# A change to a kernel

A Trainium2 kernel in Tile. Each change is traced through the code before it is run; then its result is given, and at the end why.

## The inputs

From the reference program:

~~~python
D_MODEL = 2048
BATCH = 1
SEQ = 256
DEPTH = 1
DEC_BATCH = 1
DEC_SEQ = 32
PAST_LEN = 128
CHUNK = 64
A_DK = 128
A_DV = 128
A_W = D_MODEL // 2
A_HEADS = A_W // A_DK
B_W = D_MODEL // 2
B_HEADDIM = 64
B_HEADS = B_W // B_HEADDIM
B_GROUPS = 2
B_DSTATE = 128
CONV_W = 4
B_CONV_DIM = B_W + 2 * B_GROUPS * B_DSTATE
C_W = D_MODEL // 2
C_GROUPS = 4
CMLP_CHUNK = 128
N_BRANCH = 3
D_FF = 4 * D_MODEL
IN_SIZES = (A_W, A_W, A_W, A_W, B_W, B_CONV_DIM, B_HEADS, C_W, C_W, N_BRANCH * D_MODEL)
IN_TOTAL = 4 * A_W + B_W + B_CONV_DIM + B_HEADS + 2 * C_W + N_BRANCH * D_MODEL
NORM_EPS = 1e-6
LB_FLOOR = 1e-30
kernel_name = 'hybrid_hgrn2_ssd_gmlp_stream_step'
~~~

The reference program's inputs, by name, type and shape:

~~~text
x_prompt: float32 [1, 256, 2048]
x_sample: float32 [1, 32, 2048]
state_hgrn: float32 [1, 1, 8, 128, 128]
state_ssm: float32 [1, 1, 16, 64, 128]
state_conv: float32 [1, 1, 3, 1536]
c_prompt: float32 [1, 2048]
c_sample: float32 [1, 2048]
norm1_g: float32 [1, 2048]
norm2_g: float32 [1, 2048]
w_mod: float32 [1, 2048, 12288]
b_mod: float32 [1, 12288]
w_in: float32 [1, 2048, 14864]
hgrn_lb: float32 [1, 1024]
hgrn_onorm_g: float32 [1, 1024]
ssm_conv_w: float32 [1, 4, 1536]
ssm_conv_b: float32 [1, 1536]
ssm_dt_bias: float32 [1, 16]
ssm_a_log: float32 [1, 16]
ssm_d: float32 [1, 16]
ssm_onorm_g: float32 [1, 1024]
cmlp_ln_g: float32 [1, 1024]
cmlp_ln_b: float32 [1, 1024]
cmlp_ws: float32 [1, 4, 128, 128]
cmlp_bs: float32 [1, 4, 128]
w_branch: float32 [1, 3072, 2048]
w_out: float32 [1, 2048, 2048]
w_up: float32 [1, 2048, 8192]
w_down: float32 [1, 8192, 2048]
final_g: float32 [2048]
~~~

## The kernel

This version passes the check below.

~~~python
from contextlib import ExitStack
from itertools import chain
import concourse.bass as bass
import concourse.tile as tile
from concourse import mybir
from concourse.masks import make_identity
from concourse._compat import with_exitstack
F32 = mybir.dt.float32
F32R = mybir.dt.float32r
U8 = mybir.dt.uint8
AF = mybir.ActivationFunctionType
ALU = mybir.AluOpType
PSUM = bass.MemoryType.PSUM
P = 128
D = 2048
NB = D // P
SEQ, DEC = 256, 32
T = SEQ + DEC
TX = T + 2
CH = ((0, 128), (128, 128), (256, 32))
SEGS = ((0, SEQ, 0), (SEQ, DEC, 1))
AH = 8
BH, BP, BG = 16, 64, 2
CVB = 12
DFF = 8192
EPS = 1e-6
LN2_50 = 34.657359027997264
COL_Q, COL_F, COL_I, COL_G = 0, 1024, 2048, 3072
COL_Z, COL_XBC, COL_DT = 4096, 5120, 6656
COL_U, COL_V, COL_GATE = 6672, 7696, 8720
@with_exitstack
def tile_step(ctx, tc, io, outs):
    nc = tc.nc
    V, S, G, TE = nc.vector, nc.scalar, nc.gpsimd, nc.tensor
    const = ctx.enter_context(tc.tile_pool(name="const", bufs=1))
    wpool = ctx.enter_context(tc.tile_pool(name="wpool", bufs=3))
    hpool = ctx.enter_context(tc.tile_pool(name="hpool", bufs=3 * NB))
    pmain = ctx.enter_context(tc.tile_pool(name="pmain", bufs=4, space=PSUM))
    paux = ctx.enter_context(tc.tile_pool(name="paux", bufs=2, space=PSUM))
    PRIO = 2500
    MTAG = ("raw", 5)
    MOD_VE = (3, 5)
    MOD_PARTS = (2, 4, 3, 5)
    RA, RB, RC, RD = 0.33, 0.33, 0.15, 0.67
    MODR = 1.5
    RAW, WHI, WLO = 5, 3, 3
    EVB = 6
    EVP = 1500
    uid = [0]
    def nm(s):
        uid[0] += 1
        return f"{s}_{uid[0]}"
    def aux():
        return paux.tile([P, 512], F32, tag="aux", name=nm("aux"))
    mctx = ctx.enter_context(ExitStack())
    mconst = mctx.enter_context(tc.tile_pool(name="mconst", bufs=1))
    blk = mctx.enter_context(tc.tile_pool(name="blk", bufs=34))
    tmp = mctx.enter_context(tc.tile_pool(name="tmp", bufs=10))
    sml = mctx.enter_context(tc.tile_pool(name="sml", bufs=2))
    def bt(name, n=T):
        return blk.tile([P, n], F32, tag="blk", name=nm(name))
    def ht(name, dt=F32R):
        return hpool.tile([P, TX], dt, tag="h", name=nm(name))
    def tt(name, n=T):
        return tmp.tile([P, n], F32, tag="tmp", name=nm(name), padded_shape=[P, 296])
    def et(name):
        return tmp.tile([P, T], F32, tag="ev", name=nm(name), padded_shape=[P, 296], bufs=EVB)
    def t3(name):
        return blk.tile([P, 3, P], F32, tag="t3", name=nm(name), bufs=12)
    def t1(name):
        return sml.tile([P, P], F32, tag="t1", name=nm(name), bufs=6)
    ident = const.tile([P, P], F32, name="ident")
    make_identity(nc, ident)
    ones = const.tile([P, P], F32, name="ones")
    G.memset(ones, 1.0)
    eps_c = const.tile([P, 1], F32, name="eps_c")
    G.memset(eps_c, EPS)
    triu = const.tile([P, P], F32, name="triu")
    G.affine_select(out=triu, in_=ones, pattern=[[1, P]], compare_op=ALU.is_ge,
                    fill=0.0, base=0, channel_multiplier=-1)
    rst = const.tile([P, TX], F32, name="rst")
    G.memset(rst, 1.0)
    for c0, _ in CH:
        G.memset(rst[:, c0:c0 + 1], 0.0)
    selm = const.tile([P, 2], F32, name="selm")
    V.tensor_copy(out=selm, in_=ident[:, 0:2])
    for q in range(1, 4):
        V.tensor_add(out=selm, in0=selm, in1=ident[:, 32 * q:32 * q + 2])
    lv_masks = {}
    def level_mask(pool, L):
        m = t1("lvm")
        if L == 1:
            V.tensor_copy(out=m, in_=ident)
        else:
            h = L // 2
            n = P // L
            G.memset(m, 1.0)
            if n > 1:
                G.affine_select(out=m, in_=m, pattern=[[-L, n], [0, L]], compare_op=ALU.is_ge,
                                fill=0.0, base=0, channel_multiplier=1)
            G.affine_select(out=m, in_=m, pattern=[[L, n], [0, L]] if n > 1 else [[0, L]], compare_op=ALU.is_ge,
                            fill=0.0, base=h - 1, channel_multiplier=-1)
            G.affine_select(out=m, in_=m, pattern=[[0, n], [1, L]] if n > 1 else [[1, L]], compare_op=ALU.is_ge,
                            fill=0.0, base=-h, channel_multiplier=0)
        mu = pool.tile([P, P], U8, name=f"lvm{L}")
        V.tensor_copy(out=mu, in_=m)
        lv_masks[L] = mu
    crow = t1("crow")[0:32]
    with tc.high_priority(offset=2 * PRIO):
        nc.sync.dma_start(out=crow[0:16], in_=io["c_prompt"].rearrange("o (k p) -> (o k) p", p=P))
        nc.sync.dma_start(out=crow[16:32], in_=io["c_sample"].rearrange("o (k p) -> (o k) p", p=P))
    cT = const.tile([P, NB, 32], F32, name="cT")
    V.memset(cT, 0.0)
    with tc.high_priority(offset=2 * PRIO):
        ps = aux()
        TE.transpose(ps[:, 0:32], crow, ident[0:32, 0:32])
        S.activation(out=cT[:, :, 0:2].rearrange("p k s -> p s k"),
                     in_=ps[:, 0:32].rearrange("p (s k) -> p s k", s=2), func=AF.Silu)
    ones2 = const.tile([P, 2, 32], F32, name="ones2")
    G.memset(ones2, 0.0)
    for s in range(2):
        G.memset(ones2[:, s, s:s + 1], 1.0)
    xrow = {}
    def load_x(engines, small):
        for i in range(6):
            w = min(3, NB - 3 * i) * P
            for c, (t0, n) in enumerate(CH[:2]):
                xrow[c, i] = t3("xt").rearrange("p a b -> p (a b)")[:, 0:w]
                engines[i // 3].dma_start(out=xrow[c, i], in_=io["x_prompt"][0, t0:t0 + n, i * 3 * P:i * 3 * P + w])
        for i in range(8):
            xrow[2, i] = small("xs", 2 * P)[0:DEC]
            G.dma_start(out=xrow[2, i], in_=io["x_sample"][0, :, i * 2 * P:(i + 1) * 2 * P])
    def transpose_x(j):
        ps = aux()
        for c, (t0, n) in enumerate(CH):
            i, k = divmod(j, 2 if c == 2 else 3)
            TE.transpose(ps[:, t0:t0 + n], xrow[c, i][:, k * P:(k + 1) * P], ident[0:n, 0:n])
        return ps
    with tc.high_priority(offset=2 * PRIO):
        load_x((S, nc.sync), bt)
    off = {}
    lists = ([("b_mod", 96), ("norm1_g", 16), ("norm2_g", 16)],
             [("hgrn_lb", 8), ("hgrn_onorm_g", 8), ("ssm_conv_w", 48), ("ssm_conv_b", 12), ("ssm_onorm_g", 8),
              ("cmlp_ln_g", 8), ("cmlp_ln_b", 8), ("final_g", 16)])
    pcols = []
    def load_params(i):
        tot = sum(n for _, n in lists[i])
        rows = t1("prow")[0:tot]
        r = 0
        for name, n in lists[i]:
            ap = io[name]
            if name == "ssm_conv_w":
                src = ap.rearrange("o j (k p) -> (o j k) p", p=P)
            elif name == "final_g":
                src = ap.rearrange("(k p) -> k p", p=P)
            else:
                src = ap.rearrange("o (k p) -> (o k) p", p=P)
            if i:
                G.dma_start(out=rows[r:r + n], in_=src)
            else:
                with tc.high_priority(offset=2 * PRIO):
                    nc.sync.dma_start(out=rows[r:r + n], in_=src)
            off[name] = (i, r)
            r += n
        cols = const.tile([P, tot], F32, name=f"pcol{i}")
        ps = aux()
        TE.transpose(ps[:, 0:tot], rows, ident[0:tot, 0:tot])
        V.tensor_copy(out=cols, in_=ps[:, 0:tot])
        pcols.append(cols)
    load_params(0)
    def par(name, j, n=1):
        i, r = off[name]
        return pcols[i][:, r + j:r + j + n]
    mod = const.tile([P, 6 * NB, 2], F32, name="mod")
    wm = io["w_mod"][0].rearrange("(k p) n -> p k n", p=P)
    def mod_stream(units):
        for u, (c0, w) in enumerate(units):
            ps = paux.tile([P, 512], F32, tag="modps", name=nm("modps"), bufs=2)
            nk = 1024 // w
            for q in range(NB // nk):
                with tc.high_priority(offset=PRIO):
                    raw = wpool.tile([P, nk, w], F32, tag="raw", name=nm("raw"), bufs=RAW)
                    nc.sync.dma_start(out=raw, in_=wm[:, nk * q:nk * (q + 1), c0:c0 + w])
                for i in range(nk):
                    k = nk * q + i
                    cg = k % 4
                    TE.matmul(ps[32 * cg:32 * cg + 32, 0:w], cT[:, k, :], raw[:, i, :],
                              start=k < 4, stop=k >= 12)
                if q == NB // nk - 1:
                    with tc.high_priority(offset=PRIO):
                        sb = wpool.tile([P, 512], F32, tag="modsb", name=nm("modsb"), bufs=1)
                        S.copy(out=sb[:, 0:w], in_=ps[:, 0:w])
                    mod_tail.append((c0 // P, w // P, ps, sb))
                if q == 1:
                    mod_flush()
                yield
        mod_flush()
    def mod_part_ve(part):
        for u in range(4):
            c0 = part * D + u * 512
            acc = [wpool.tile([P, 512], F32, tag="macc", name=nm("macc"), bufs=2) for _ in range(2)]
            for q in range(8):
                with tc.high_priority(offset=PRIO):
                    raw = wpool.tile([P, 2, 512], F32, tag=MTAG[0], name=nm("mraw"), bufs=MTAG[1])
                    nc.sync.dma_start(out=raw, in_=wm[:, 2 * q:2 * q + 2, c0:c0 + 512])
                for i in range(2):
                    for s in range(2):
                        cs = cT[:, 2 * q + i, s:s + 1]
                        if q == 0 and i == 0:
                            V.tensor_scalar_mul(out=acc[s], in0=raw[:, i], scalar1=cs)
                        else:
                            V.scalar_tensor_tensor(out=acc[s], in0=raw[:, i], scalar=cs, in1=acc[s],
                                                   op0=ALU.mult, op1=ALU.add)
                if q == 1:
                    mod_flush()
                yield
            ps = paux.tile([P, 512], F32, tag="modps", name=nm("modps"), bufs=2)
            mod_tail.append((part * NB + u * 4, 0, ps, acc))
        mod_flush()
    def mod_parts(parts):
        for part in parts:
            if part in MOD_VE:
                yield from mod_part_ve(part)
                continue
            for half in range(2):
                ps = paux.tile([P, 512], F32, tag="modps", name=nm("modps"), bufs=2)
                c0 = part * D + half * 1024
                for k in range(NB):
                    with tc.high_priority(offset=PRIO):
                        raw = wpool.tile([P, 1024], F32, tag=MTAG[0], name=nm("mraw"), bufs=MTAG[1])
                        nc.sync.dma_start(out=raw, in_=wm[:, k, c0:c0 + 1024])
                    for cg in range(4):
                        TE.matmul(ps[32 * cg:32 * cg + 32, 0:256], cT[:, k, :], raw[:, cg * 256:(cg + 1) * 256],
                                  start=k == 0, stop=k == NB - 1)
                    if k == 1:
                        mod_flush()
                    yield
                with tc.high_priority(offset=PRIO):
                    sb = wpool.tile([P, 256], F32, tag="modsb", name=nm("modsb"), bufs=1)
                    S.copy(out=sb, in_=ps[:, 0:256])
                mod_tail.append((part * NB + half * 8, 0, ps, sb))
        mod_flush()
    mod_tail = []
    def mod_flush():
        while mod_tail:
            j, n, ps, sb = mod_tail.pop()
            if n:
                for b in range(n):
                    TE.matmul(ps[:, 2 * b:2 * b + 2], sb[:, b * P:(b + 1) * P], selm, start=True, stop=True)
                V.tensor_tensor(out=mod[:, j:j + n, :],
                                in0=ps[:, 0:2 * n].rearrange("p (b s) -> p b s", s=2),
                                in1=par("b_mod", j, n).unsqueeze(2).to_broadcast([P, n, 2]), op=ALU.add)
            else:
                nb = 2
                if type(sb) is list:
                    nb = 1
                    acc, sb = sb, wpool.tile([P, 256], F32, tag="modsb", name=nm("modsb"), bufs=1)
                    for s in range(2):
                        for cg in range(4):
                            TE.matmul(ps[32 * cg:32 * cg + 32, 0:P], ones2[:, s], acc[s][:, cg * P:(cg + 1) * P],
                                      start=s == 0, stop=s == 1)
                    S.copy(out=sb[:, 0:P], in_=ps[:, 0:P])
                for b in range(nb):
                    TE.transpose(ps[:, b * P:(b + 1) * P], sb[:, b * P:(b + 1) * P], ident)
                v = ps[:, 0:nb * P].rearrange("p (b g r) -> p g b r", b=nb, r=32)
                m = mod[:, j:j + 4 * nb, :].rearrange("p (g b) s -> p g b s", b=nb)
                V.tensor_tensor(out=m, in0=v[:, :, :, 0:2], op=ALU.add,
                                in1=par("b_mod", j, 4 * nb).rearrange("p (g b) -> p g b", b=nb).unsqueeze(3)
                                .to_broadcast([P, 4, nb, 2]))
    KG = ((0, 2), (2, 2), (4, 2), (6, 2), (8, 4), (12, 4))
    boot = [(part * D + k0 * P, nk * P) for k0, nk in KG for part in (0, 1)]
    mods = chain(mod_stream(boot), mod_parts(MOD_PARTS))
    mod_count = [0]
    def mod_steps(n):
        for _ in range(n):
            next(mods, None)
            mod_count[0] += 1
    def mod_drain(last):
        todo = 4 * NB + 2 * NB * (MOD_PARTS.index(last) + 1) + 2
        while mod_count[0] < todo:
            mod_steps(1)
    def product(w2d, col0, ncols, ahi, alo, evac, row0=0, n=T):
        evac2 = lambda j0, pts: [evac(j0 + b, p) for b, p in enumerate(pts)]
        nk = len(ahi)
        wv = w2d[row0:row0 + nk * P, :].rearrange("(k p) n -> p k n", p=P)
        for c0 in range(0, ncols, 256):
            product_group(wv, col0 + c0, nk, ahi, alo, evac2, c0 // P, n)
    ticks, mod_rate = [0.0], [RA]
    def product_part(wv, cols, k0, nk, ahi, alo, accs, first):
        with tc.high_priority(offset=PRIO):
            raw = wpool.tile([P, nk, 1024 // nk], F32, tag="raw", name=nm("raw"), bufs=RAW)
            for n, c in enumerate(cols):
                nc.sync.dma_start(out=raw[:, :, n * 256:(n + 1) * 256], in_=wv[:, k0:k0 + nk, c:c + 256])
            whi, wlo = halves(raw)
        pts = [pmain.tile([P, T], F32, tag="mm", name=nm("mm")) for _ in accs]
        for b, pt in enumerate(pts):
            cs = slice(b * P, (b + 1) * P)
            for i in range(nk):
                k = k0 + i
                TE.matmul(pt, whi[:, i, cs], alo[k], start=i == 0, stop=False)
                TE.matmul(pt, whi[:, i, cs], ahi[k], start=False, stop=False)
                TE.matmul(pt, wlo[:, i, cs], ahi[k], start=False, stop=i == nk - 1)
        with tc.high_priority(offset=EVP):
            for acc, pt in zip(accs, pts):
                if first:
                    S.copy(out=acc, in_=pt)
                else:
                    V.tensor_add(out=acc, in0=acc, in1=pt)
    def halves(raw):
        whi = wpool.tile(list(raw.shape), F32R, tag="whi", name=nm("whi"), bufs=WHI)
        wlo = wpool.tile(list(raw.shape), F32R, tag="wlo", name=nm("wlo"), bufs=WLO)
        S.copy(out=whi, in_=raw)
        V.tensor_sub(out=wlo, in0=raw, in1=whi)
        return whi, wlo
    def weights(wv, col, q):
        with tc.high_priority(offset=PRIO):
            raw = wpool.tile([P, 4, 256], F32, tag="raw", name=nm("raw"), bufs=RAW)
            nc.sync.dma_start(out=raw, in_=wv[:, q:q + 4, col:col + 256])
            return halves(raw)
    def product_group(wv, col, nk, ahi, alo, evac, j0, n=T):
        pts = [pmain.tile([P, n], F32, tag="mm", name=nm("mm")) for _ in range(2)]
        for q in range(0, nk, 4):
            whi, wlo = weights(wv, col, q)
            for b in range(2):
                cs = slice(b * P, (b + 1) * P)
                for i in range(4):
                    k = q + i
                    TE.matmul(pts[b], whi[:, i, cs], alo[k], start=k == 0, stop=False)
                    TE.matmul(pts[b], whi[:, i, cs], ahi[k], start=False, stop=False)
                    TE.matmul(pts[b], wlo[:, i, cs], ahi[k], start=False, stop=k == nk - 1)
            ticks[0] += mod_rate[0]
            mod_steps(int(ticks[0]))
            ticks[0] %= 1
        with tc.high_priority(offset=EVP):
            evac(j0, pts)
    rsb = bt("rsb")
    st = sml.tile([P, 3, 10], F32, tag="xst", name="xst", bufs=1)
    V.memset(st, 0.0)
    with tc.high_priority(offset=PRIO):
        for i in range(8):
            for c, src in ((c, xrow.get((c, i))) for c in range(3)):
                if src is not None:
                    n, w = src.shape
                    junk = aux()
                    S.activation(out=junk[0:n, 0:w], in_=src, func=AF.Square, accum_out=st[0:n, c, i:i + 1])
    mod_steps(8)
    V.tensor_reduce(out=st[:, :, 8], in_=st[:, :, 0:8], axis=mybir.AxisListType.X, op=ALU.add)
    S.activation(out=st[:, :, 9], in_=st[:, :, 8], func=AF.Sqrt, scale=1.0 / D, bias=eps_c)
    V.reciprocal(out=st[:, :, 8], in_=st[:, :, 9])
    ps = aux()
    for c, (t0, n) in enumerate(CH):
        TE.matmul(ps[:, t0:t0 + n], st[0:n, c, 8:9].to_broadcast([n, P]), ident[0:n, 0:n],
                  start=True, stop=True)
    V.tensor_copy(out=rsb[:, 0:T], in_=ps[:, 0:T])
    xn = {}
    def make_xn(k0, nk):
        for j in range(k0, k0 + nk):
            ps = transpose_x(j)
            xn[j] = ht("xn", F32)[:, 0:T]
            V.tensor_mul(out=xn[j], in0=ps[:, 0:T], in1=rsb[:, 0:T])
    s1 = const.tile([P, NB, 2], F32, name="s1")
    s2 = const.tile([P, NB, 2], F32, name="s2")
    def mod_scale(dst, name, part, j0, n):
        V.scalar_tensor_tensor(out=dst[:, j0:j0 + n, :], in0=mod[:, part * NB + j0:part * NB + j0 + n, :],
                               scalar=1.0, in1=par(name, j0, n).unsqueeze(2).to_broadcast([P, n, 2]),
                               op0=ALU.add, op1=ALU.mult)
    hhi, hlo = [], []
    def make_h(k0, nk):
        mod_flush()
        mod_scale(s1, "norm1_g", 1, k0, nk)
        for j in range(k0, k0 + nk):
            hf = tt("hf")
            for t0, n, s in SEGS:
                la = S.activation(out=hf[:, t0:t0 + n], in_=xn[j][:, t0:t0 + n], func=AF.Identity,
                             scale=s1[:, j, s:s + 1], bias=mod[:, j, s:s + 1])
            hi, lo = ht("hhi")[:, 0:T], ht("hlo")[:, 0:T]
            V.tensor_copy(out=hi, in_=hf)
            last = V.tensor_sub(out=lo, in0=hf, in1=hi)
            hhi.append(hi)
            hlo.append(lo)
        return last.ins, la.ins
    win = io["w_in"][0]
    wv_in = win.rearrange("(k p) n -> p k n", p=P)
    lbt = mconst.tile([P, 6, AH], F32, name="lbt")
    lb, lnlb, ln1m, om, cdf = (lbt[:, i] for i in range(5))
    def setup_a():
        for L in (128, 64, 32, 16, 8, 4, 2, 1):
            level_mask(const, L)
        tq = lbt[:, 5]
        V.tensor_sub(out=tq, in0=par("hgrn_lb", 0, AH), in1=par("hgrn_lb", 0, AH))
        S.activation(out=tq, in_=tq, func=AF.Exp)
        V.reciprocal(out=lb, in_=tq)
        V.tensor_mul(out=tq, in0=tq, in1=lb)
        V.tensor_sub(out=lb, in0=tq, in1=tq)
        V.tensor_scalar(out=tq, in0=lb, scalar1=1e-30, scalar2=float(2.0 ** 50), op0=ALU.max, op1=ALU.mult)
        S.activation(out=lnlb, in_=tq, func=AF.Ln)
        V.tensor_scalar_add(out=lnlb, in0=lnlb, scalar1=-LN2_50)
        V.tensor_scalar(out=om, in0=lb, scalar1=-1.0, scalar2=1.0, op0=ALU.mult, op1=ALU.add)
        S.activation(out=ln1m, in_=om, func=AF.Ln)
        V.tensor_sub(out=cdf, in0=ln1m, in1=lnlb)
    bA, kA, qA, gA, vA = {}, {}, {}, {}, {}
    def evac_f(h0, pts):
        hs = range(len(pts))
        az, l1, sp = ([et(x) for _ in pts] for x in ("az", "l1", "sp"))
        for i in hs:
            S.activation(out=az[i], in_=pts[i], func=AF.Abs)
        ld = tc.keep_in_program_order(S.preload_act_table_set("natural_log_exp_and_others"))
        with tc.issue_after(ld.ins):
            for i in hs:
                S.activation(out=az[i], in_=az[i], func=AF.Exp, scale=-1.0)
            for i in hs:
                S.activation(out=l1[i], in_=az[i], func=AF.Ln, bias=1.0)
                V.scalar_tensor_tensor(out=sp[i], in0=pts[i], scalar=0.0, in1=l1[i], op0=ALU.max, op1=ALU.add)
                V.scalar_tensor_tensor(out=l1[i], in0=pts[i], scalar=0.0, in1=l1[i], op0=ALU.min, op1=ALU.subtract)
            for i in hs:
                h, ls, dd = h0 + i, l1[i], az[i]
                S.activation(out=dd, in_=ls, func=AF.Abs, bias=cdf[:, h:h + 1])
                S.activation(out=dd, in_=dd, func=AF.Exp, scale=-1.0)
                S.activation(out=dd, in_=dd, func=AF.Ln, bias=1.0)
                kA[h] = bt("kA")
                S.activation(out=kA[h], in_=sp[i], func=AF.Exp, scale=-1.0, bias=ln1m[:, h:h + 1])
                V.tensor_scalar(out=ls, in0=ls, scalar1=ln1m[:, h:h + 1], scalar2=lnlb[:, h:h + 1],
                                op0=ALU.add, op1=ALU.max)
                V.tensor_add(out=ls, in0=ls, in1=dd)
                bA[h] = bt("bA")
                V.tensor_tensor_scan(out=bA[h], data0=rst[:, 0:T], data1=ls, initial=0.0, op0=ALU.mult, op1=ALU.add)
    def to_tokens(dst, src):
        pt = aux()
        for c, (t0, n) in enumerate(CH):
            TE.transpose(pt[0:n, c * P:(c + 1) * P], src[:, t0:t0 + n], ident)
        S.copy(out=dst[:, 0:2], in_=pt[:, 0:2 * P].rearrange("p (c f) -> p c f", c=2))
        V.tensor_copy(out=dst[0:DEC, 2], in_=pt[0:DEC, 2 * P:3 * P])
    def evac_i(h, ps):
        iv = et("iv")
        S.copy(out=iv, in_=ps)
        vA[h] = t3("vA")
        to_tokens(vA[h], iv)
    def evac_q(h, ps):
        qA[h] = bt("qA")
        S.activation(out=qA[h], in_=ps, func=AF.Silu)
    def evac_g(h, ps):
        gA[h] = bt("gA")
        S.activation(out=gA[h], in_=ps, func=AF.Silu)
    oA = {}
    def mixer_a(h):
        q, k, b = qA[h], kA[h], bA[h]
        att = tt("att")
        G.memset(att, 0.0)
        for L in (1, 2, 4, 8, 16, 32, 64, 128):
            W = T if L <= 32 else SEQ
            if L > 1:
                n, hf = W // L, L // 2
                v3 = lambda a: a[:, 0:W].rearrange("p (n l) -> p n l", l=L)
                br = v3(b)[:, :, hf - 1:hf].to_broadcast([P, n, hf])
                z = tt("z")
                zv = v3(z)
                V.tensor_tensor(out=zv[:, :, 0:hf], in0=br, in1=v3(b)[:, :, 0:hf], op=ALU.subtract)
                V.tensor_tensor(out=zv[:, :, hf:L], in0=v3(b)[:, :, hf:L], in1=br, op=ALU.subtract)
                S.activation(out=z[:, 0:W], in_=z[:, 0:W], func=AF.Exp)
                V.tensor_tensor(out=zv[:, :, 0:hf], in0=zv[:, :, 0:hf], in1=v3(k)[:, :, 0:hf], op=ALU.mult)
                V.tensor_tensor(out=zv[:, :, hf:L], in0=zv[:, :, hf:L], in1=v3(q)[:, :, hf:L], op=ALU.mult)
                zl, zr = z, z
            else:
                zl, zr = k, q
            pa = aux()
            for c, (t0, m) in enumerate(CH):
                if t0 < W:
                    TE.matmul(pa[0:m, t0:t0 + m], zl[:, t0:t0 + m], zr[:, t0:t0 + m], start=True, stop=True)
            mk = lv_masks[L]
            V.copy_predicated(out=att[:, 0:SEQ].rearrange("p (c t) -> p c t", t=P),
                              mask=mk.unsqueeze(1).to_broadcast([P, 2, P]),
                              data=pa[:, 0:SEQ].rearrange("p (c t) -> p c t", t=P))
            if W == T:
                V.copy_predicated(out=att[0:DEC, SEQ:T], mask=mk[0:DEC, 0:DEC], data=pa[0:DEC, SEQ:T])
        eb = tt("eb")
        S.activation(out=eb[:, 128:T], in_=b[:, 128:T], func=AF.Exp)
        qe = tt("qe")
        V.tensor_mul(out=qe[:, 128:T], in0=eb[:, 128:T], in1=q[:, 128:T])
        kd = tt("kd")
        for c, (t0, n) in enumerate(CH):
            S.activation(out=kd[:, t0:t0 + n], in_=b[:, t0:t0 + n], func=AF.Exp, scale=-1.0,
                         bias=b[:, t0 + n - 1:t0 + n])
        V.tensor_mul(out=kd, in0=kd, in1=k)
        kt = t3("kt")
        to_tokens(kt, kd)
        sA = t1("sA")
        G.dma_start(out=sA, in_=io["state_hgrn"][0, 0, h])
        pst = aux()
        for c, (t0, n) in enumerate(CH):
            TE.matmul(pst[:, c * P:(c + 1) * P], kt[0:n, c], vA[h][0:n, c], start=True, stop=True)
        st = [t1("stA") for _ in range(3)]
        V.tensor_copy(out=st[0], in_=pst[:, 0:P])
        V.scalar_tensor_tensor(out=st[1], in0=st[0], scalar=eb[:, 255:256], in1=pst[:, P:2 * P],
                               op0=ALU.mult, op1=ALU.add)
        V.scalar_tensor_tensor(out=st[2], in0=sA, scalar=eb[:, 287:288], in1=pst[:, 2 * P:3 * P],
                               op0=ALU.mult, op1=ALU.add)
        G.dma_start(out=outs[2][0, 0, h], in_=st[1])
        G.dma_start(out=outs[5][0, 0, h], in_=st[2])
        po = aux()
        for c, (t0, n) in enumerate(CH):
            TE.matmul(po[:, t0:t0 + n], vA[h][0:n, c], att[0:n, t0:t0 + n], start=True, stop=c == 0)
            if c:
                TE.matmul(po[:, t0:t0 + n], st[0] if c == 1 else sA, qe[:, t0:t0 + n], start=False, stop=True)
        sq = tt("sq")
        S.activation(out=sq, in_=po[:, 0:T], func=AF.Square)
        r = inv_rms(sq, 1.0 / P)
        oA[h] = q
        V.scalar_tensor_tensor(out=oA[h], in0=po[:, 0:T], scalar=par("hgrn_onorm_g", h), in1=r[:, 0:T],
                               op0=ALU.mult, op1=ALU.mult)
        V.tensor_mul(out=oA[h], in0=oA[h], in1=gA[h])
    def inv_rms(sq, scale):
        pq = aux()
        TE.matmul(pq[:, 0:T], ones, sq[:, 0:T], start=True, stop=True)
        r = tt("rms")
        S.activation(out=r[:, 0:T], in_=pq[:, 0:T], func=AF.Sqrt, scale=scale, bias=eps_c)
        V.reciprocal(out=r[:, 0:T], in_=r[:, 0:T])
        return r
    each = lambda ev: (lambda j0, pts: [ev(j0 + b, p) for b, p in enumerate(pts)])
    def split_y(ys):
        his, los = [], []
        for j in range(8):
            hi, lo = ht("yhi")[:, 0:T], ht("ylo")[:, 0:T]
            S.copy(out=hi, in_=ys[j])
            V.tensor_sub(out=lo, in0=ys[j], in1=hi)
            his.append(hi)
            los.append(lo)
        return his, los
    HX = T + 6
    xbc = {}
    cstT = mconst.tile([P, 36], F32, name="cstT")
    def setup_conv():
        cst = sml.tile([36, P], F32, tag="cst", name="cst", bufs=1)
        G.dma_start(out=cst, in_=io["state_conv"][0, 0].rearrange("t (k p) -> (t k) p", p=P))
        ps = aux()
        TE.transpose(ps[:, 0:36], cst, ident[0:36, 0:36])
        V.tensor_copy(out=cstT, in_=ps[:, 0:36])
    cnew = mconst.tile([P, 2, 3, CVB], F32, name="cnew")
    def evac_xbc(j, ps):
        xp = tmp.tile([P, HX], F32, tag="ev", name=nm("xp"), padded_shape=[P, 296], bufs=EVB)
        G.memset(xp[:, 0:3], 0.0)
        S.copy(out=xp[:, 3:3 + SEQ], in_=ps[:, 0:SEQ])
        G.tensor_copy(out=xp[:, 259:262], in_=cstT.rearrange("p (t k) -> p t k", k=CVB)[:, :, j])
        S.copy(out=xp[:, 262:HX], in_=ps[:, SEQ:T])
        G.tensor_copy(out=cnew[:, 0, :, j], in_=xp[:, 256:259])
        G.tensor_copy(out=cnew[:, 1, :, j], in_=xp[:, 291:294])
        cv = tmp.tile([P, 291], F32, tag="ev", name=nm("cv"), padded_shape=[P, 296], bufs=EVB)
        V.tensor_scalar(out=cv, in0=xp[:, 0:291], scalar1=par("ssm_conv_w", j), scalar2=par("ssm_conv_b", j),
                        op0=ALU.mult, op1=ALU.add)
        for i in range(1, 4):
            V.scalar_tensor_tensor(out=cv, in0=xp[:, i:i + 291], scalar=par("ssm_conv_w", i * CVB + j), in1=cv,
                                   op0=ALU.mult, op1=ALU.add)
        xbc[j] = bt("xbc")
        S.activation(out=xbc[j][:, 0:SEQ], in_=cv[:, 0:SEQ], func=AF.Silu)
        S.activation(out=xbc[j][:, SEQ:T], in_=cv[:, 259:291], func=AF.Silu)
    zB = {}
    def evac_z(j, ps):
        zB[j] = bt("zB")
        S.activation(out=zB[j], in_=ps, func=AF.Silu)
    def pair_rows(out, j, rows):
        for a in range(2):
            TE.matmul(out[a * BP:(a + 1) * BP], ident[0:BH, 2 * j + a:2 * j + a + 1].to_broadcast([BH, BP]), rows,
                      start=True, stop=True)
    dtc = mconst.tile([BH, 4], F32, name="dtc")
    dcol = mconst.tile([P, BH // 2], F32, name="dcol")
    def setup_dt():
        with nc.allow_non_contiguous_dma("16 values each"):
            G.dma_start(out=dtc[:, 0:1], in_=io["ssm_dt_bias"].rearrange("o h -> h o"))
            G.dma_start(out=dtc[:, 1:2], in_=io["ssm_a_log"].rearrange("o h -> h o"))
            G.dma_start(out=dtc[:, 2:3], in_=io["ssm_d"].rearrange("o h -> h o"))
        S.activation(out=dtc[:, 3:4], in_=dtc[:, 1:2], func=AF.Exp)
        V.tensor_scalar_mul(out=dtc[:, 3:4], in0=dtc[:, 3:4], scalar1=-1.0)
        ps = aux()
        for j in range(BH // 2):
            pair_rows(ps[:, j:j + 1], j, dtc[:, 2:3])
        V.tensor_copy(out=dcol, in_=ps[:, 0:BH // 2])
    dts = {}
    def do_dt():
        wdt = tmp.tile([P, NB, BH], F32, tag="tmp", name="wdt")
        with nc.allow_non_contiguous_dma("16 columns"):
            G.dma_start(out=wdt, in_=win[:, COL_DT:COL_DT + BH].rearrange("(k p) n -> p k n", p=P))
        wh = tmp.tile([P, NB, BH], F32R, tag="tmp", name="wdth")
        wl = tmp.tile([P, NB, BH], F32R, tag="tmp", name="wdtl")
        S.copy(out=wh, in_=wdt)
        V.tensor_sub(out=wl, in0=wdt, in1=wh)
        ps = aux()
        for k in range(NB):
            TE.matmul(ps[0:BH, 0:T], wh[:, k], hlo[k], start=k == 0, stop=False)
            TE.matmul(ps[0:BH, 0:T], wh[:, k], hhi[k], start=False, stop=False)
            TE.matmul(ps[0:BH, 0:T], wl[:, k], hhi[k], start=False, stop=k == NB - 1)
        z, l1, dt, dd = (tt(x)[0:BH, :] for x in ("zdt", "ldt", "dt", "ddt"))
        ac, ea = (mconst.tile([BH, T], F32, name=x) for x in ("acum", "eacum"))
        S.activation(out=z, in_=ps[0:BH, 0:T], func=AF.Identity, bias=dtc[:, 0:1])
        S.activation(out=l1, in_=z, func=AF.Abs)
        S.activation(out=l1, in_=l1, func=AF.Exp, scale=-1.0)
        S.activation(out=l1, in_=l1, func=AF.Ln, bias=1.0)
        V.scalar_tensor_tensor(out=dt, in0=z, scalar=0.0, in1=l1, op0=ALU.max, op1=ALU.add)
        V.tensor_scalar_mul(out=l1, in0=dt, scalar1=dtc[:, 3:4])
        V.tensor_tensor_scan(out=ac, data0=rst[0:BH, 0:T], data1=l1, initial=0.0, op0=ALU.mult, op1=ALU.add)
        for c, (t0, n) in enumerate(CH):
            S.activation(out=dd[:, t0:t0 + n], in_=ac[:, t0:t0 + n], func=AF.Exp, scale=-1.0,
                         bias=ac[:, t0 + n - 1:t0 + n])
        V.tensor_mul(out=dd, in0=dd, in1=dt)
        S.activation(out=ea[:, 128:T], in_=ac[:, 128:T], func=AF.Exp)
        pt = aux()
        for c, (t0, n) in enumerate(CH):
            for i, a in enumerate((dt, ac, dd)):
                o = (c * 3 + i) * BH
                TE.transpose(pt[0:n, o:o + BH], a[:, t0:t0 + n], ident[0:BH, 0:BH])
        tkm = mconst.tile([P, 3, 3, BH], F32, name="tkm")
        V.tensor_copy(out=tkm[:, 0:2], in_=pt[:, 0:6 * BH].rearrange("p (c i h) -> p c i h", c=2, i=3))
        V.tensor_copy(out=tkm[0:DEC, 2], in_=pt[0:DEC, 6 * BH:9 * BH].rearrange("p (i h) -> p i h", i=3))
        eal = mconst.tile([P, 2, BH], F32, name="eal")
        dg = mconst.tile([BH, 2, BH], F32, name="dg")
        for i, col in enumerate((255, 287)):
            V.tensor_scalar_mul(out=dg[:, i], in0=ident[0:BH, 0:BH], scalar1=ea[:, col:col + 1])
        pe = aux()
        TE.matmul(pe[:, 0:2 * BH], ones[0:BH, :], dg.rearrange("p i h -> p (i h)"), start=True, stop=True)
        V.tensor_copy(out=eal, in_=pe[:, 0:2 * BH].rearrange("p (i h) -> p i h", i=2))
        dts.update(ac=ac, ea=ea, tkm=tkm, eal=eal)
    ssB = {}
    cbB, btB = {}, {}
    def mixer_b_cb(g):
        Bf, Cf = xbc[8 + g], xbc[10 + g]
        pc = aux()
        for c, (t0, n) in enumerate(CH):
            TE.matmul(pc[0:n, t0:t0 + n], Bf[:, t0:t0 + n], Cf[:, t0:t0 + n], start=True, stop=True)
        cb = cbB[g] = bt("cb")
        V.tensor_tensor(out=cb[:, 0:SEQ].rearrange("p (c t) -> p c t", t=P),
                        in0=pc[:, 0:SEQ].rearrange("p (c t) -> p c t", t=P),
                        in1=triu.unsqueeze(1).to_broadcast([P, 2, P]), op=ALU.mult)
        V.tensor_tensor(out=cb[0:DEC, SEQ:T], in0=pc[0:DEC, SEQ:T], in1=triu[0:DEC, 0:DEC], op=ALU.mult)
        btB[g] = t3("btk")
        to_tokens(btB[g], Bf)
    def mixer_b(j):
        g = j // 4
        ac, ea, tkm, eal = (dts[n] for n in ("ac", "ea", "tkm", "eal"))
        Cf, cb, btk = xbc[10 + g], cbB[g], btB[g]
        ssm_rows = lambda ap: ap[0, 0].rearrange("(j a) p n -> j (a p) n", a=2)[j]
        sin = t1("sin")
        G.dma_start(out=sin, in_=ssm_rows(io["state_ssm"]))
        pi = aux()
        TE.transpose(pi[:, 0:P], sin, ident)
        snT = t1("snT")
        S.copy(out=snT, in_=pi[:, 0:P])
        px = aux()
        xdt, xdd, st = t3("xdt"), t3("xdd"), t3("stB")
        for c, (t0, n) in enumerate(CH):
            TE.transpose(px[0:n, c * P:(c + 1) * P], xbc[j][:, t0:t0 + n], ident)
        for i, dst in ((0, xdt), (2, xdd)):
            h2 = lambda a: a.rearrange("p c (h d) -> p c h d", d=BP)
            V.tensor_tensor(out=h2(dst[:, 0:2]), in0=h2(px[:, 0:256].rearrange("p (c f) -> p c f", c=2)),
                            in1=tkm[:, 0:2, i, 2 * j:2 * j + 2].unsqueeze(3).to_broadcast([P, 2, 2, BP]), op=ALU.mult)
            V.tensor_tensor(out=h2(dst[0:DEC, 2:3]), in0=h2(px[0:DEC, 256:384].rearrange("p (c f) -> p c f", c=1)),
                            in1=tkm[0:DEC, 2:3, i, 2 * j:2 * j + 2].unsqueeze(3).to_broadcast([DEC, 1, 2, BP]),
                            op=ALU.mult)
        pn = aux()
        for c, (t0, n) in enumerate(CH):
            TE.matmul(pn[:, c * P:(c + 1) * P], btk[0:n, c], xdd[0:n, c], start=True, stop=True)
        S.copy(out=st[:, 0], in_=pn[:, 0:P])
        for c in (1, 2):
            src = st[:, 0] if c == 1 else snT
            V.tensor_tensor(out=st[:, c].rearrange("p (h d) -> p h d", d=BP),
                            in0=src.rearrange("p (h d) -> p h d", d=BP),
                            in1=eal[:, c - 1, 2 * j:2 * j + 2].unsqueeze(2).to_broadcast([P, 2, BP]), op=ALU.mult)
        V.tensor_add(out=st[:, 1:3], in0=st[:, 1:3], in1=pn[:, P:3 * P].rearrange("p (c n) -> p c n", c=2))
        pf = aux()
        for i in range(2):
            TE.transpose(pf[:, i * P:(i + 1) * P], st[:, 1 + i], ident)
        so = [t1("so") for _ in range(2)]
        for i, o in ((0, 3), (1, 6)):
            S.copy(out=so[i], in_=pf[:, i * P:(i + 1) * P])
            G.dma_start(out=ssm_rows(outs[o]), in_=so[i])
        py = aux()
        for a in range(2):
            hh = 2 * j + a
            pa = aux()
            TE.matmul(pa[:, 0:T], ident[0:BH, hh:hh + 1].to_broadcast([BH, P]), ac, start=True, stop=True)
            m = tt("m")
            for c, (t0, n) in enumerate(CH):
                V.tensor_scalar(out=m[0:n, t0:t0 + n], in0=pa[0:n, t0:t0 + n],
                                scalar1=tkm[0:n, c, 1, hh:hh + 1], scalar2=0.0, op0=ALU.subtract, op1=ALU.min)
            for n, t0, w in ((P, 0, SEQ), (DEC, SEQ, DEC)):
                S.activation(out=m[0:n, t0:t0 + w], in_=m[0:n, t0:t0 + w], func=AF.Exp)
                V.tensor_mul(out=m[0:n, t0:t0 + w], in0=m[0:n, t0:t0 + w], in1=cb[0:n, t0:t0 + w])
            for c, (t0, n) in enumerate(CH):
                TE.matmul(py[a * BP:(a + 1) * BP, t0:t0 + n], xdt[0:n, c, a * BP:(a + 1) * BP], m[0:n, t0:t0 + n],
                          start=True, stop=True)
        po = aux()
        TE.matmul(po[:, 0:P], st[:, 0], Cf[:, 128:256], start=True, stop=True)
        TE.matmul(po[:, P:160], snT, Cf[:, 256:T], start=True, stop=True)
        pair_rows(po[:, 160:320], j, ea[:, 128:T])
        e2 = tt("e2")
        S.copy(out=e2[:, 0:160], in_=po[:, 160:320])
        V.tensor_mul(out=e2[:, 0:160], in0=e2[:, 0:160], in1=po[:, 0:160])
        y = xbc[j]
        V.scalar_tensor_tensor(out=y, in0=y, scalar=dcol[:, j:j + 1], in1=py[:, 0:T], op0=ALU.mult, op1=ALU.add)
        V.tensor_add(out=y[:, 128:T], in0=y[:, 128:T], in1=e2[:, 0:160])
        V.tensor_mul(out=y, in0=y, in1=zB[j])
        sq = tt("sq")
        S.activation(out=sq, in_=y, func=AF.Square)
        if j % 4 == 0:
            ssB[g] = bt("ssB")
            G.tensor_copy(out=ssB[g], in_=sq[:, 0:T])
        else:
            G.tensor_add(out=ssB[g], in0=ssB[g], in1=sq[:, 0:T])
        if j % 4 == 3:
            r = inv_rms(ssB[g], 1.0 / 512)
            for i in range(4 * g, 4 * g + 4):
                V.scalar_tensor_tensor(out=xbc[i], in0=xbc[i], scalar=par("ssm_onorm_g", i), in1=r[:, 0:T],
                                       op0=ALU.mult, op1=ALU.mult)
    merged, mhi, mlo = {}, {}, {}
    G0 = 8
    sg0 = {}
    def evac_gate0(j, ps):
        sg0[j] = ps
        S.activation(out=sg0[j], in_=ps, func=AF.Sigmoid)
    def branch(kk, first, y, last=False):
        yhi, ylo = split_y(y)
        wv_b = io["w_branch"][0][kk * 1024:(kk + 1) * 1024, :].rearrange("(k p) n -> p k n", p=P)
        sg = sg0 if first else {}
        def evac_gate(j, ps):
            sg[j] = et("sg")
            S.activation(out=sg[j], in_=ps, func=AF.Sigmoid)
        def evac_y(j, ps):
            if first:
                merged[j] = sg[j] if j < G0 else bt("mrg")
                V.tensor_mul(out=merged[j], in0=sg[j], in1=ps)
            else:
                V.tensor_mul(out=sg[j], in0=sg[j], in1=ps)
                V.tensor_add(out=merged[j], in0=merged[j], in1=sg[j])
                if last:
                    mhi[j] = blk.tile([P, T], F32R, tag="blk", name=nm("mhi"))
                    S.copy(out=mhi[j], in_=merged[j])
                    mlo[j] = blk.tile([P, T], F32R, tag="blk", name=nm("mlo"))
                    V.tensor_sub(out=mlo[j], in0=merged[j], in1=mhi[j])
        for j0 in range(0, NB, 2):
            if j0 not in sg:
                product_group(wv_in, COL_GATE + kk * D + j0 * P, NB, hhi, hlo, each(evac_gate), j0)
            product_group(wv_b, j0 * P, 8, yhi, ylo, each(evac_y), j0)
            yield
    def steps(gen, n):
        for _ in range(n):
            next(gen, None)
    wsT = mconst.tile([P, 4, P], F32, name="wsT")
    bsb = mconst.tile([P, 4, P], F32, name="bsb")
    def setup_c():
        wsr = [t1("wsr") for _ in range(4)]
        for g in range(4):
            G.dma_start(out=wsr[g], in_=io["cmlp_ws"][0, g])
        ps = aux()
        for g in range(4):
            TE.transpose(ps[:, g * P:(g + 1) * P], wsr[g], ident)
        V.tensor_copy(out=wsT, in_=ps.rearrange("p (g t) -> p g t", t=P))
        G.affine_select(out=wsT, in_=wsT, pattern=[[0, 4], [1, P]], compare_op=ALU.is_ge, fill=0.0,
                        base=0, channel_multiplier=-1)
        G.dma_start(out=bsb, in_=io["cmlp_bs"][0].partition_broadcast(P))
    vC, uC = {}, {}
    mean = {}
    def evac_v(j, ps):
        vC[j] = ps
        S.activation(out=vC[j], in_=ps, func=AF.Gelu)
        if j == 0:
            mean["s"] = bt("sumC")
            G.tensor_copy(out=mean["s"], in_=vC[j])
        else:
            G.tensor_add(out=mean["s"], in0=mean["s"], in1=vC[j])
    def evac_u(j, ps):
        uC[j] = ps
        S.activation(out=uC[j], in_=ps, func=AF.Gelu)
    def mixer_c():
        pm = aux()
        TE.matmul(pm[:, 0:T], ones, mean["s"], start=True, stop=True)
        mu = bt("mu")
        S.activation(out=mu, in_=pm[:, 0:T], func=AF.Copy, scale=1.0 / 1024)
        ss = bt("ssC")
        for j in range(8):
            V.tensor_sub(out=vC[j], in0=vC[j], in1=mu)
            sq = ss if j == 0 else tt("sq")
            S.activation(out=sq[:, 0:T], in_=vC[j], func=AF.Square)
            if j:
                G.tensor_add(out=ss, in0=ss, in1=sq[:, 0:T])
        rs = inv_rms(ss, 1.0 / 1024)
        vt = []
        for j in range(8):
            V.tensor_mul(out=vC[j], in0=vC[j], in1=rs[:, 0:T])
            V.tensor_scalar(out=vC[j], in0=vC[j], scalar1=par("cmlp_ln_g", j), scalar2=par("cmlp_ln_b", j),
                            op0=ALU.mult, op1=ALU.add)
            vt.append(t3("vtC"))
            to_tokens(vt[j], vC[j])
            G.dma_start(out=outs[8][0, 0, :, j * P:(j + 1) * P], in_=vt[j][0:DEC, 2])
        return vt
    def finish_c(j, vt):
        g = j // 2
        pm = aux()
        for c, (t0, n) in enumerate(CH):
            TE.matmul(pm[:, t0:t0 + n], vt[j][0:n, c], wsT[0:n, g, 0:n], start=True, stop=True)
        y = tt("yC")
        V.tensor_tensor(out=y[:, 0:SEQ].rearrange("p (c t) -> p c t", t=P),
                        in0=pm[:, 0:SEQ].rearrange("p (c t) -> p c t", t=P),
                        in1=bsb[:, g:g + 1, :].to_broadcast([P, 2, P]), op=ALU.add)
        V.tensor_add(out=y[:, SEQ:T], in0=pm[:, SEQ:T], in1=bsb[:, g, 0:DEC])
        V.tensor_mul(out=uC[j], in0=uC[j], in1=y)
    part = ([(COL_V, j, each(evac_v)) for j in range(0, 8, 2)] + [(COL_U, j, each(evac_u)) for j in range(0, 8, 2)]
            + [(COL_XBC, j, each(evac_xbc)) for j in range(8, CVB, 2)]
            + [(COL_GATE + 2 * D, j, each(evac_gate0)) for j in range(0, G0, 2)])
    accs = [[bt("acc") for _ in range(2)] for _ in part]
    make_xn(*KG[0])
    last = make_h(*KG[0])
    make_xn(*KG[1])
    need = [sum(2 * NB * n // 8 for _, n in KG[:i + 1]) for i in range(len(KG))]
    done, made, e = need[0], 1, 0.0
    for g, (k0, nk) in enumerate(KG):
        if g == 3:
            with tc.issue_after(last[0]), tc.issue_after(last[1]):
                load_params(1)
                setup_conv()
                setup_c()
                setup_dt()
                setup_a()
        m = 4 // nk
        for n in range(0, len(part), m):
            e += MODR if done < need[-1] + 2 else RA
            while e >= 1 or (n == 0 and made <= g and done < need[made]):
                mod_steps(1)
                done += 1
                e -= 1
            while made < len(KG) and (done >= need[made] + 2 or n == 0 and made <= g):
                last = make_h(*KG[made])
                made += 1
                if made < len(KG):
                    make_xn(*KG[made])
            es = part[n:n + m]
            product_part(wv_in, [c0 + j * P for c0, j, _ in es], k0, nk, hhi, hlo,
                         [a for acc in accs[n:n + m] for a in acc], g == 0)
            if g == len(KG) - 1:
                with tc.high_priority(offset=EVP):
                    for (c0, j, ev), acc in zip(es, accs[n:n + m]):
                        ev(j, acc)
    do_dt()
    vt = mixer_c()
    for j in range(8):
        finish_c(j, vt)
    mixer_b_cb(0)
    mixer_b_cb(1)
    bC = branch(2, True, uC)
    for h in range(0, AH, 2):
        product_group(wv_in, COL_F + h * P, NB, hhi, hlo, evac_f, h)
        product_group(wv_in, COL_I + h * P, NB, hhi, hlo, each(evac_i), h)
        product_group(wv_in, COL_Q + h * P, NB, hhi, hlo, each(evac_q), h)
        product_group(wv_in, COL_G + h * P, NB, hhi, hlo, each(evac_g), h)
        mixer_a(h)
        mixer_a(h + 1)
        steps(bC, 2)
    bA_ = None
    mod_rate[0] = RB
    for j in range(0, 8, 2):
        product_group(wv_in, COL_XBC + j * P, NB, hhi, hlo, each(evac_xbc), j)
        product_group(wv_in, COL_Z + j * P, NB, hhi, hlo, each(evac_z), j)
        mixer_b(j)
        mixer_b(j + 1)
        if bA_ is None:
            bA_ = branch(0, False, oA)
        steps(bA_, 2)
    ps = aux()
    TE.transpose(ps[0:72, 0:P], cnew.rearrange("p s t k -> p (s t k)"), ident)
    cno = sml.tile([72, P], F32, tag="cno", name="cno", bufs=1)
    V.tensor_copy(out=cno, in_=ps[0:72, 0:P])
    G.dma_start(out=outs[4][0, 0].rearrange("t (k p) -> (t k) p", p=P), in_=cno[0:36])
    G.dma_start(out=outs[7][0, 0].rearrange("t (k p) -> (t k) p", p=P), in_=cno[36:72])
    load_x((nc.sync, nc.sync), tt)
    mod_rate[0] = RD
    steps(branch(1, False, xbc, True), 8)
    mod_drain(3)
    x1, h2hi, h2lo = [], [], []
    mod_scale(s2, "norm2_g", 4, 0, NB)
    def evac_out(j, ps):
        hi, lo = ht("h2hi"), ht("h2lo")
        for t0, n, s in SEGS:
            V.scalar_tensor_tensor(out=x1[j][:, t0:t0 + n], in0=ps[:, t0:t0 + n],
                                   scalar=mod[:, 2 * NB + j, s:s + 1], in1=x1[j][:, t0:t0 + n],
                                   op0=ALU.mult, op1=ALU.add)
        for t0, n, s in SEGS:
            S.activation(out=hi[:, t0:t0 + n], in_=x1[j][:, t0:t0 + n], func=AF.Copy, scale=s2[:, j, s:s + 1])
        for t0, n, s in SEGS:
            V.scalar_tensor_tensor(out=lo[:, t0:t0 + n], in0=x1[j][:, t0:t0 + n], scalar=s2[:, j, s:s + 1],
                                   in1=hi[:, t0:t0 + n], op0=ALU.mult, op1=ALU.subtract)
        V.tensor_copy(out=hi[:, T:TX], in_=mod[:, 3 * NB + j])
        V.tensor_sub(out=lo[:, T:TX], in0=mod[:, 3 * NB + j], in1=hi[:, T:TX])
        h2hi.append(hi)
        h2lo.append(lo)
        if j == 0:
            S.activation(out=rst[:, 0:T], in_=x1[j], func=AF.Square)
        else:
            sq = et("sq")
            S.activation(out=sq, in_=x1[j], func=AF.Square)
            (V if j > NB - 4 else G).tensor_add(out=rst[:, 0:T], in0=rst[:, 0:T], in1=sq)
    wv_out = io["w_out"][0].rearrange("(k p) n -> p k n", p=P)
    for j in range(0, NB, 2):
        for i in (j, j + 1):
            x1.append(ht("x1", F32)[:, 0:T])
            S.copy(out=x1[i], in_=transpose_x(i)[:, 0:T])
        product_group(wv_out, j * P, NB, mhi, mlo, each(evac_out), j)
    mod_rate[0] = RC
    mctx.close()
    npool = ctx.enter_context(tc.tile_pool(name="npool", bufs=4))
    def nt(name):
        return npool.tile([P, T], F32, tag="nt", name=nm(name), padded_shape=[P, TX], bufs=8)
    def x_tile(name):
        return npool.tile([P, T], F32, tag="x", name=nm(name), bufs=NB)
    def rms2():
        ps = aux()
        TE.matmul(ps[:, 0:T], ones, rst[:, 0:T], start=True, stop=True)
        S.activation(out=rst[:, 0:T], in_=ps[:, 0:T], func=AF.Sqrt, scale=1.0 / D, bias=eps_c)
        V.reciprocal(out=rst[:, 0:T], in_=rst[:, 0:T])
    wup, wdn = io["w_up"][0], io["w_down"][0]
    NS = DFF // D
    yacc = {}
    fin, turned = {}, {}
    stage = [npool.tile([P, 3, 512], F32, name=f"stage{q}", bufs=1) for q in range(4)]
    def final(j):
        sq = nt("sqf")
        S.activation(out=sq, in_=x1[j], func=AF.Square)
        if j == 0 or j >= NB - 2:
            fin[j] = sq
        else:
            (V if j > NB - 6 else G).tensor_add(out=fin[0], in0=fin[0], in1=sq)
        V.tensor_scalar_mul(out=x1[j], in0=x1[j], scalar1=par("final_g", j))
    def turn(j):
        pt = turned[j] = aux()
        for c, (t0, n) in enumerate(CH):
            TE.transpose(pt[0:n, c * P:(c + 1) * P], x1[j][:, t0:t0 + n], ident)
        if j < NB - 2:
            st = stage[j // 4][:, :, (j % 4) * P:(j % 4 + 1) * P]
            S.copy(out=st[:, 0:2], in_=pt[:, 0:SEQ].rearrange("p (c f) -> p c f", c=2))
            V.tensor_copy(out=st[0:DEC, 2], in_=pt[0:DEC, SEQ:3 * P])
    for sl in range(NS):
        uhi, ulo = {}, {}
        def evac_up(j, ps):
            if sl == 0 and j == 0:
                rms2()
            r = npool.tile([P, TX], F32, tag="nt", name=nm("r"), bufs=8)
            V.tensor_mul(out=r, in0=ps, in1=rst)
            for t0, n, s in SEGS:
                S.activation(out=r[:, t0:t0 + n], in_=r[:, t0:t0 + n], func=AF.Relu, bias=r[:, T + s:T + s + 1])
            r = r[:, 0:T]
            V.tensor_mul(out=r, in0=r, in1=r)
            uhi[j] = npool.tile([P, T], F32R, tag="u", name=nm("uhi"), bufs=36)
            ulo[j] = npool.tile([P, T], F32R, tag="u", name=nm("ulo"), bufs=36)
            S.copy(out=uhi[j], in_=r)
            V.tensor_sub(out=ulo[j], in0=r, in1=uhi[j])
        def evac_dn(j, ps):
            if sl == 0:
                yacc[j] = x_tile("yacc")
                V.tensor_copy(out=yacc[j], in_=ps)
                return
            y = ps
            if sl < NS - 1:
                y = yacc[j]
                V.tensor_add(out=y, in0=y, in1=ps)
            if sl >= NS - 2:
                for t0, n, s in SEGS:
                    V.scalar_tensor_tensor(out=x1[j][:, t0:t0 + n], in0=y[:, t0:t0 + n],
                                           scalar=mod[:, 5 * NB + j, s:s + 1], in1=x1[j][:, t0:t0 + n],
                                           op0=ALU.mult, op1=ALU.add)
            if sl == NS - 1:
                final(j)
                if j % 2 and j > 2:
                    turn(j - 3)
                    turn(j - 2)
        product(wup, sl * D, D, h2hi, h2lo, evac_up, n=TX)
        product(wdn, 0, D, [uhi[j] for j in range(NB)], [ulo[j] for j in range(NB)], evac_dn, row0=sl * D)
    pr = paux.tile([P, 512], F32, tag="modps", name="pr", bufs=2)
    parts = [0, NB - 2, NB - 1]
    for c, (t0, n) in enumerate(CH):
        for j in parts:
            TE.matmul(pr[0:n, c:c + 1], fin[j][:, t0:t0 + n], ones[:, 0:1], start=j == 0, stop=j == NB - 1)
    turn(NB - 2)
    turn(NB - 1)
    rc = npool.tile([P, 3], F32, name="rc", bufs=1)
    V.memset(rc, 1.0)
    S.activation(out=rc[:, 0:2], in_=pr[:, 0:2], func=AF.Sqrt, scale=1.0 / D, bias=eps_c)
    S.activation(out=rc[0:DEC, 2:3], in_=pr[0:DEC, 2:3], func=AF.Sqrt, scale=1.0 / D, bias=eps_c[0:DEC])
    V.reciprocal(out=rc, in_=rc)
    for q in range(4):
        for c, (t0, n) in enumerate(CH):
            w = 2 * P if q == 3 else 4 * P
            todo = [(stage[q][0:n, c, 0:w], stage[q][0:n, c, 0:w])]
            if q == 3:
                todo += [(stage[q][0:n, c, (j % 4) * P:(j % 4 + 1) * P], turned[j][0:n, c * P:(c + 1) * P])
                         for j in parts[1:]]
            for i, (o, x) in enumerate(todo):
                if c == 1 or i == 1:
                    S.activation(out=o, in_=x, func=AF.Copy, scale=rc[0:n, c:c + 1])
                else:
                    V.tensor_scalar_mul(out=o, in0=x, scalar1=rc[0:n, c:c + 1])
        fs = slice(q * 512, (q + 1) * 512)
        nc.sync.dma_start(out=outs[0][0, :, fs].rearrange("(c p) f -> p c f", p=P), in_=stage[q][:, 0:2])
        nc.sync.dma_start(out=outs[1][0, :, fs], in_=stage[q][0:DEC, 2])
_INS = ["x_prompt", "x_sample", "state_hgrn", "state_ssm", "state_conv", "c_prompt", "c_sample",
        "norm1_g", "norm2_g", "w_mod", "b_mod", "w_in", "hgrn_lb", "hgrn_onorm_g", "ssm_conv_w",
        "ssm_conv_b", "ssm_dt_bias", "ssm_a_log", "ssm_d", "ssm_onorm_g", "cmlp_ln_g", "cmlp_ln_b",
        "cmlp_ws", "cmlp_bs", "w_branch", "w_out", "w_up", "w_down", "final_g"]
_OUTS = [(1, 256, 2048), (1, 32, 2048), (1, 1, 8, 128, 128), (1, 1, 16, 64, 128), (1, 1, 3, 1536),
         (1, 1, 8, 128, 128), (1, 1, 16, 64, 128), (1, 1, 3, 1536), (1, 1, 32, 1024)]
def kernel(**inputs):
    import numpy as _np
    import concourse.bacc as _bacc
    import concourse.tile as _tile
    from concourse import mybir as _mybir
    from concourse.bass_utils import run_bass_kernel_spmd as _run
    nc = _bacc.Bacc("TRN2", target_bir_lowering=False, num_devices=1)
    arrays, io, outs = {}, {}, []
    for name in _INS:
        a = _np.ascontiguousarray(inputs[name])
        arrays[f"in_{name}_dram"] = a
        io[name] = nc.dram_tensor(f"in_{name}_dram", a.shape, _mybir.dt.from_np(a.dtype), kind="ExternalInput").ap()
    for i, shape in enumerate(_OUTS):
        outs.append(nc.dram_tensor(f"out_{i}_dram", shape, _mybir.dt.float32, kind="ExternalOutput").ap())
    with _tile.TileContext(nc) as tc:
        tile_step(tc, io, outs)
    r = _run(nc, [arrays], core_ids=[0])
    return tuple(r.results[0][f"out_{i}_dram"] for i in range(len(_OUTS)))
~~~

## The check

Each version is built for the chip and then run in the instruction-level simulator with its race detector on. The run must end, and the outputs must be finite and agree with the reference within bounds. A version can fail by a data race, a semaphore race, a deadlock, NaN or inf, wrong values, a read of memory that it has not written, or a refusal by the build. The simulator fills memory that was never written with NaN and refuses most reads of bytes that still belong to an earlier tile. Tile gives a tile its slot at its first write; tiles of one tag take their slots in the order in which the code first writes them, while other ready work may be reordered; a deadlock over slots is found when the kernel is built.

## Change 1, to the kernel above

~~~diff
--- before.py
+++ after.py
@@ -39,9 +39,9 @@
     paux = ctx.enter_context(tc.tile_pool(name="paux", bufs=2, space=PSUM))
     PRIO = 2500
     MTAG = ("raw", 5)
-    MOD_VE = (3, 5)
+    MOD_VE = (5,)
     MOD_PARTS = (2, 4, 3, 5)
-    RA, RB, RC, RD = 0.33, 0.33, 0.15, 0.67
+    RA, RB, RC, RD = 0.46, 0.46, 0.15, 0.3
     MODR = 1.5
     RAW, WHI, WLO = 5, 3, 3
     EVB = 6
@@ -871,6 +871,7 @@
     mod_rate[0] = RD
     steps(branch(1, False, xbc, True), 8)
     mod_drain(3)
+    mod_rate[0] = 0.0
     x1, h2hi, h2lo = [], [], []
     mod_scale(s2, "norm2_g", 4, 0, NB)
     def evac_out(j, ps):
~~~

### Trace

1. The hunks in order:
   - `MOD_VE = (5,)`: part 3 of `mod` leaves `mod_part_ve` (tags `macc`, `raw`, `modps`, and `modsb` in its flush) for the TensorE branch of `mod_parts` (tags `raw`, `modps`, `modsb`).
   - `RA, RB, RC, RD = 0.46, 0.46, 0.15, 0.3`: how many `mods` steps are traced between product chunks.
   - `mod_rate[0] = 0.0` after `mod_drain(3)`: no steps in the `w_out` phase, until `mod_rate[0] = RC`.

2. Does part 3 still take the number of steps that `mod_drain` assumes? The VE form yields 4 × 8 = 32 times, the TensorE form 2 × 16 = 32. `boot` yields 8 units × 4 plus 4 units × 8 = 64. `mod_drain(3)` asks for 64 + 32·3 + 2 = 162. The second half of part 3 puts its tail on `mod_tail` in call 161, which then enters part 5 with `q == 0`. Call 162 has `q == 1` and runs `mod_flush()` before its yield. All of part 3 is written by call 162.

3. Is the new route for part 3 right in value? Half 0 has c0 = 6144, and cg takes columns cg·256 to cg·256+255 into PSUM partitions 32cg..32cg+31. `start=k == 0` falls once in each quadrant, so the four groups do not clear one another's bits, as the Trainium skill's PSUM page gives the clearing region. `sb` is [128, 256], and two transposes give `(b g r)`. The output view `(g b)` puts block 2g+b in its place, 48 + 8·half onward. All 16 blocks are covered, and operands are F32 as in the instruction's other uses.

4. Calls in the boot loop. `mod_steps(8)` gives done = 8. Each trip adds 1.5; after 7 trips done = 18 and `make_h` 1 is met; after 28 trips done = 50. Trip 39 gives 58.5 added, so done = 66, e = 0.5. `made` is ahead of g at every n = 0, so nothing is forced. The other 17 trips add 7.82: e = 8.32, eight calls, `mod_count` = 74.

5. Ticks of `product_group` afterwards. The A phase has 4·16 = 64, and `bC` has 4·2 + 4·6 = 32: 96 · 0.46 = 44.16. The B phase has 4·8 = 32, and `bA_` has 8·6 = 48: 80 · 0.46 = 36.8. `branch(1, ...)` has 48 · 0.3 = 14.4. The sum is 95.36, so the count is 169 with 0.36 carried. `mod_drain(3)` finds 169 ≥ 162 and adds nothing. Parts 2, 4 and 3 are written before `mod_scale(s2, ...)` and `evac_out` read them.

6. With rate 0.0, `w_out` adds int(0.36) = 0 calls. Part 5 stands at 9 of its 32 yields. Is it complete when `evac_dn` reads `mod[:, 5 * NB + j]`? The first read is at sl = 2. Each slice has 32 up ticks and 32 down ticks, so 2·64 + 32 = 160 ticks come before its down product: 0.36 + 24.0 = 24.36, 24 calls, count 193. Part 5 needs 160 + 32 + 1 = 193; the last call pushes u = 3 and takes the final `mod_flush()`. The 24th call falls at tick 158, since 0.36 + 158·0.15 = 24.06. The read of j = 0 needs only u = 0 and follows tick 164. The margin is small for the last block, but j = 12 is read far later still, after tick 188. A rounding loss of one call would put it at about tick 165, still ahead of that read.

7. The pause leaves call 169 in u = 1, `q == 0`: u = 0 is on `mod_tail`, and the new `acc` pair is to be written while both `macc` slots belong to u = 0. The matmuls that free them are traced in call 170, at feed-forward tick 5. Can this lock? Those matmuls need the finished u = 0 accumulators, `ones2` and a `modps` slot. The `modps` tile of part 3 was flushed in call 162. None of them needs a `raw` tile, `blk`, `npool` or the blocked write, so they are ready work that can be taken early.

8. The u = 1 raw tile holds one of five `raw` slots meanwhile, and `w_out` passes 32 raw tiles. They do not feed the flush, so no cycle closes even if slots turn in order. The old rates already traced a u boundary in the feed-forward phase: count 183 at its start, with calls 185 and 186 separated by six or seven raw tiles, more than the five slots.

9. `modsb` has one slot. Part 3's half 1 is read by transposes in call 162, ahead of u = 0's first write of it in call 170. `modps` has two slots and at most two tiles overlap between halves. Pool sizes are unchanged, because both branches' tags and `macc` remain. `mctx.close()` frees none of `wpool`, `const` or `paux`, which part 5 uses across it.

10. Nothing found reaches a failure. The riskiest access is the read of `mod[:, 5 * NB + j, s:s + 1]` in slice 2; the closing `mod_flush()` of `mod_parts`/`mod_part_ve`, reached at count 193 before tick 160, closes it. The long hold of the `macc` pair is the remaining doubt, and it has no cycle. The forecast is a pass.

Verdict before the run: it passes the check (chance of passing: 92 in 100).

### Result

The version passed the check.

## Why change 1 passed

A near version read memory that it had not written, or went out of bounds:

~~~text
RuntimeError: Attempt to read data for sbuf tensor mod_163 (id: 37) accessed memory that's uninitialized
~~~

From that version to this one:

~~~diff
--- before.py
+++ after.py
@@ -42,5 +42,5 @@
     MOD_VE = (5,)
     MOD_PARTS = (2, 4, 3, 5)
-    RA, RB, RC, RD = 0.33, 0.33, 0.15, 0.67
+    RA, RB, RC, RD = 0.46, 0.46, 0.15, 0.3
     MODR = 1.5
     RAW, WHI, WLO = 5, 3, 3
~~~

The place most easily broken is `mod[:, 5 * NB + j, s:s + 1]` in `evac_dn`, first read at sl = 2. The generator must have written a column in program order before that read is traced. This rule comes from the code, and the message reports its breach.

Calls 1–160 cover `boot` and parts 2, 4 and 3. In part 5, blocks 12–15 are written by the last `mod_flush()`, in call 193. The line `RA, RB, RC, RD = 0.46, 0.46, 0.15, 0.3` gives 74 + 95 = 169 calls before `w_out`. `mod_rate[0] = 0.0` adds none. RC then adds the other 24 by feed-forward tick 158; j = 12 is read after tick 188.

The near version, with the same pause, had 72 calls after boot and 90.24 ticks' worth after it, so 162. At tick 188 it stands at 162 + int(0.24 + 28.2) = 190, short of 193. By this count its first read of an unwritten column is `mod` at j = 12, and the message names `mod_163`. The message does not give the column. `mod_drain(3)` stops at 162 and does not cover part 5.

The starting kernel also reached 162. Its `w_out` ticks at 0.67 brought that to 183, and call 193 came at tick 63.

On a chip. No chip run of this version is shown, and a pass in the simulator leaves that open.

The trace in hindsight. The forecast was right. Step 6 decided it: 169 calls at the start of the feed-forward part, 193 at tick 158, before the read of j = 12 after tick 188. Recounting gives the same 74, 95.36, 169 and 193. The run settles the doubt of steps 7 and 8 over the long hold of the `macc` pair and the u = 1 `raw` tile: the build found no cycle over slots. The trace did not test the old rates together with the pause, which would have shown that the rate line is what makes the pause safe.

To carry over. When a change slows or pauses a generator that writes a buffer between other work, count its calls up to each read of that buffer, the last columns included, and check which part the explicit drain covers.
